# A change to a kernel

A Trainium2 kernel in raw Bass. Each change is traced through the code before it is run; then its result is given, and at the end why.

## The inputs

From the reference program:

~~~python
D_MODEL = 2048
BATCH = 1
SEQ = 256
DEPTH = 2
GRID_W = 64
CTX_LEN = 256
N_EVEN = (DEPTH + 1) // 2
N_ODD = DEPTH // 2
POOL_WINDOWS = (2, 4, 8, 16)
N_POOL = 4
POOL_W = D_MODEL // 2
POOL_GROUP = POOL_W // N_POOL
RWKV_W = D_MODEL // 2
RWKV_HEAD = 64
RWKV_HEADS = RWKV_W // RWKV_HEAD
LORA_W = 64
GN_EPS = 64e-5
ATT_HEADS = 16
HEAD_DIM = D_MODEL // ATT_HEADS
KV_HEADS = 4
GROUP = ATT_HEADS // KV_HEADS
ATT_W = ATT_HEADS * HEAD_DIM
KV_W = KV_HEADS * HEAD_DIM
AXIS_DIM = HEAD_DIM // 2
ROPE_THETA = 10000.0
Q_BLOCK = 128
EV_GATE_W = POOL_W + RWKV_W
EV_IN = POOL_W + 3 * RWKV_W + 4 * LORA_W + EV_GATE_W
EV_SPLITS = (POOL_W, POOL_W + RWKV_W, POOL_W + 2 * RWKV_W, POOL_W + 3 * RWKV_W,
             POOL_W + 3 * RWKV_W + 2 * LORA_W, POOL_W + 3 * RWKV_W + 4 * LORA_W)
OD_IN = ATT_W + 2 * KV_W + ATT_W
DEEPNORM_ALPHA = (2 * DEPTH) ** 0.25
DEEPNORM_BETA = (8 * DEPTH) ** -0.25
DEPTH_2 = 1
N_MEM = 256
D_MIX = D_MODEL
GROUP_W = D_MIX // 4
GLA_HEADS = 4
def setup_inputs(seed=0):
    out = dict(first_inputs(seed))
    for name, value in second_inputs(seed + 1).items():
        if name != "x":
            out[name + "_2"] = value
    return out
def setup_inputs(seed=0):
    import zlib
    import numpy as np
    out = dict(_drawn_inputs(seed))
    spreads = {}
    factors = {'c_ctx': 2.729,
     'mod_b': 8.0,
     'pool_scale': 8.0,
     'rw_mu_lora': 4.712,
     'rw_w2': 8.0,
     'rw_a0': 8.0,
     'rw_k_k': 8.0,
     'rw_k_a': 7.379,
     'rw_gn_g': 8.0,
     'rw_gn_b': 8.0,
     'q_norm_g': 8.0,
     'k_norm_g': 8.0,
     'gla_gk_b_2': 5.535,
     'gla_norm_g_2': 8.0,
     'hy_ffn_b1_2': 8.0,
     'hy_ffn_b2_2': 7.44,
     'hy_sin_freq_2': 8.0,
     'grp_norm_g_2': 4.238,
     'mem_norm_g_2': 8.0,
     'final_norm_g_2': 2.741}
    for name, (base, spread) in spreads.items():
        noise = np.random.default_rng([zlib.crc32(name.encode()), seed]).standard_normal(out[name].shape)
        drawn = base * np.exp(spread * noise) if base else spread * noise
        out[name] = __import__('jax').numpy.asarray(drawn.astype(out[name].dtype))
    for name, factor in factors.items():
        out[name] = (out[name] * factor).astype(out[name].dtype)
    return out
~~~

## The kernel

This version passes the check below. Parts that the changes do not touch are left out, as marked.

~~~python
from contextlib import ExitStack
import numpy as np
import concourse.bass as bass
from concourse import mybir
F32 = mybir.dt.float32
F32R = mybir.dt.float32r
ALU = mybir.AluOpType
ACT = mybir.ActivationFunctionType
AXX = mybir.AxisListType.X
P = 128
D = 2048
KT = D // P
T = 256
SEQ2 = 2 * T
HPS = 8
# ... lines 16 to 22 stand in the diff
PIECE = 2048
ALPHA = 4.0 ** 0.25
C1 = -0.5 * float(np.exp(-0.5))
GN_EPS = 64e-5
# ... lines 27 to 34 left out
def _pack(parts):
    at, cols, off = {}, [], 0
    for name, a in parts:
        a = np.asarray(a, np.float64)
        full = np.zeros((P, a.shape[1]))
        full[: a.shape[0]] = a
        at[name] = (off, a.shape[1])
        cols.append(full)
        off += a.shape[1]
    return np.concatenate(cols, 1).astype(np.float32), at
def constants_main():
    i = np.arange(P)
    same = (i[:, None] // 64) == (i[None, :] // 64)
# ... lines 48 to 51 left out
    scan = np.ones((P, T))
    scan[:, ::64] = 0.0
# ... lines 54 to 67 stand in the diff
    t = np.arange(T)
    rows = []
# ... lines 70 to 72 left out
    return _pack([(f"cnt{g}", r) for g, r in enumerate(rows)])
# ... lines 74 to 80 left out
def _rows(m):
    k = m.shape[0] // P
# ... lines 83 to 106 left out
    tt = pos / np.float32(T)
# ... lines 108 to 136 left out
NVEC = _o
# ... lines 138 to 148 left out
MUL, ADD, SUB, POW = ALU.mult, ALU.add, ALU.subtract, ALU.pow
LAT, CTX = 0, 1
SHIFT, SCALE, GATE = 0, 1, 2
# ... lines 152 to 160 left out
        self.ap, self.at, self.end = ap, base, end
    def take(self, n):
        a, self.at = self.at, self.at + n
# ... lines 164 to 170 left out
    def at(self, *name):
        return self.named.get(name) or self.unknown(name)
# ... lines 173 to 176 left out
    def then_inc(self, sem, n):
        return self
class Eng:
# ... lines 180 to 183 left out
    def n(self, *names, sem=None, by=1):
        s = sem or self.sem
        c = self.table.counts[s] = self.table.counts.get(s, 0) + by
        for name in names:
            self.table.named[name] = (s, c)
        if sem is None:
            self.tail = (s, c)
        return self.table.sems.get(s), by
    def here(self, *name):
        self.table.named[name] = self.tail
    def last(self):
        return self.tail
    def wait_ge(self, sem, count):
        if self.e is not None and self.had.get(sem, 0) < count:
            self.had[sem] = count
            self.e.wait_ge(self.table.sems[sem], count)
    def tt(self, o, a, b, op):
        return Nothing() if self.e is None else self.e.tensor_tensor(o, a, b, op)
    def ts(self, o, a, s1, s2, op0, op1=None):
        if self.e is None:
            return Nothing()
        return self.e.tensor_scalar(o, a, s1, None, op0) if op1 is None else self.e.tensor_scalar(o, a, s1, s2, op0, op1)
    def stt(self, o, a, s, b, op0, op1):
        return Nothing() if self.e is None else self.e.scalar_tensor_tensor(o, a, s, b, op0, op1)
    def cp(self, o, a):
        return Nothing() if self.e is None else self.e.tensor_copy(o, a)
# ... lines 210 to 223 left out
    def act(self, o, a, f, scale=1.0, bias=0.0, accum=None):
        if self.e is None:
            return Nothing()
        if accum is not None:
            return self.e.activation(o, a, f, bias=bias, scale=scale, accum_out=accum)
        return self.e.activation(o, a, f, bias=bias, scale=scale)
    def mm(self, o, l, r, start, stop):
        return Nothing() if self.e is None else self.e.matmul(o, l, r, start=start, stop=stop)
# ... lines 232 to 237 left out
        self.slot, self.use, self.base, self.m, self.n, self.after = slot, use, base, m, n, after
# ... lines 239 to 246 left out
        self.c0, self.kind, self.args, self.bank = c0, kind, args, None
class Blocks:
    def __init__(self, number, piece, off, last, blocks):
        self.number, self.piece, self.off, self.last, self.blocks = number, piece, off, last, blocks
# ... lines 251 to 271 left out
        self.r, self.v, self.kp, self.t1 = (t(256) for _ in range(4))
# ... lines 273 to 277 left out
        self.S = [t(64), t(64)]
        self.dc = t(16)
        o = t(3584)
        q = lambda a: o[:, a:a + 256]
        self.rs, self.sq, self.k, self.lw, self.bc, self.ag, self.kk, self.bb = (q(256 * i) for i in range(8))
        self.BE = o[:, 2048:2560]
        self.E = o[:, 2560:3328]
        self.E3 = [self.E[:, 256 * i:256 * i + 256] for i in range(3)]
        self.E2D = q(3328)
        hc = lambda ap: ap.rearrange("p (h c a n) -> p h c a n", h=2, c=2, a=2)
        self.LR, self.KR = hc(o[:, 0:512]), hc(o[:, 512:1024])
# ... lines 289 to 295 left out
        self.y, self.yc, self.ysq = q(2816), q(3072), q(3328)
# ... lines 297 to 315 left out
def layout(nc, ctx, I, out):
    M = Memory()
    M.I, M.out = I, out
    def sb(name, n):
        return ctx.enter_context(nc.sbuf_tensor(name, [P, n], F32))
    cm_np, cm_at = constants_main()
# ... lines 322 to 324 left out
    M.bank = [ctx.enter_context(nc.psum_tensor(f"bank{i}", [P, 512], F32))[:] for i in range(2)]
    lanes = [ctx.enter_context(nc.psum_tensor(f"lane{i}", [P, 1536], F32))[:] for i in range(2)]
    M.bank += [a[:, 512 * i:512 * i + 512] for a in lanes for i in range(3)]
    M.pair = [a[:, 0:1024].rearrange("p (b n) -> p b n", b=2) for a in lanes]
    M.cm = sb("cm", cm_np.shape[1])[:]
    M.vec = sb("vec", NVEC)[:]
    M.vx = sb("vx", 16)[:]
    M.smod = sb("smod", KT * 32)[:]
# ... lines 333 to 342 stand in the diff
    views = {}
    def R(ap):
        key = ap.offset, ap.shape[1]
# ... lines 346 to 348 left out
    at = lambda o, n: arena[:, o:o + n]
    XR = free_words - 3 * PIECE
# ... lines 351 to 353 left out
    M.R, M.at = R, at
    def C(name, rows=P):
        a, n = cm_at[name]
        return M.cm[0:rows, a:a + n]
    M.C = C
    M.ident, M.nh = C("ident"), C("neghalf")
    M.SI = [M.cm[:, cm_at[f"sc{d}"][0]:cm_at[f"sc{d}"][0] + 128] for d in range(2)]
    M.vcol = lambda name, i: M.vec[:, VEC_AT[name][0] + i:VEC_AT[name][0] + i + 1]
    M.v0 = lambda n, w: M.vec[:, VEC_AT[n][0]:VEC_AT[n][0] + w]
    M.w0h, M.a0h, M.omka, M.ps_h = M.small[:, 0:16], M.small[:, 16:32], M.small[:, 32:40], M.small[:, 48:56]
    M.mv = [M.modv[:, 96 * l:96 * l + 96].rearrange("p (f s) -> p f s", s=2) for l in range(2)]
    M.mb = [M.vec[:, VEC_AT["mod_b"][0] + 48 * l:VEC_AT["mod_b"][0] + 48 * l + 48] for l in range(2)]
# ... lines 366 to 368 left out
    M.modcol = modcol
    sp = Space(arena, 0, free_words)
    M.h0 = Pair("h0", sp.take(KT * SEQ2), sp.take(KT * SEQ2), KT, R)
    M.hT = M.h0.x
    mark_mix = KT * SEQ2 + 8 * SEQ2
    M.mix_r = at(KT * SEQ2, 8 * SEQ2).rearrange("p (k t) -> p k t", k=8)
    M.lora = [sp.take(256).rearrange("p (j n) -> p j n", j=2) for _ in range(2)]
    lraw = sp.take(2 * 516)
    M.tw, M.ta = sp.take(512), sp.take(512)
    seg2 = lambda ap: ap.rearrange("p (s t) -> p s t", s=2)
    M.wd_p, M.ad_p = seg2(lraw[:, 0:516]), seg2(lraw[:, 516:1032])
    M.rkv = [[seg2(sp.take(516)) for _ in range(3)] for _ in range(2)]
    M.sg = [sp.take(512) for _ in range(2)]
    M.o_d = [lraw[:, 0:512], lraw[:, 512:1024]]
    M.lane = [Lane(sp.take), Lane(sp.take)]
    M.stage = [sp.take(512) for _ in range(2)]
    M.spill = nc.dram_tensor("spill", [16, P, 512], F32, kind="Internal").ap()
    M.spill_mix = nc.dram_tensor("spill_mix", [8, P, 512], F32, kind="Internal").ap()
    assert sp.at <= XR, (sp.at, XR)
    M.parts = [(R(at(XR + i * PIECE, PIECE // 2)), R(at(XR + i * PIECE + PIECE // 2, PIECE // 2))) for i in range(3)]
    sp.at = mark_mix
    M.mix_p = sp.take(8 * SEQ2).rearrange("p (k t) -> p k t", k=8)
    M.x_tm = sp.take(4 * D).rearrange("p (t n) -> p t n", t=4)
    mark_pool = sp.at
    M.cpool = sp.take(cp_np.shape[1])
    M.cnt = [M.cpool[:, cp_at[f"cnt{g}"][0]:cp_at[f"cnt{g}"][0] + T].unsqueeze(1).to_broadcast([P, 2, T]) for g in range(4)]
    M.poolw = sp.take(2048).rearrange("p (g k n) -> p g k n", g=4, k=2)
    M.mix = Mixed("mix", [at(mark_mix + k * SEQ2, SEQ2) if k < 8 else at(KT * SEQ2 + (k - 8) * SEQ2, SEQ2) for k in range(KT)],
                  [at(k * SEQ2, SEQ2) for k in range(KT)], R)
    PADW = 272
    M.pads = [sp.take(2 * PADW) for _ in range(8)]
    M.apad = [seg2(a) for a in M.pads]
    M.sums = [[seg2(sp.take(2 * PADW)) for _ in range(2)] for _ in range(2)]
    M.sgp = at(0, 8 * 512).rearrange("p (f t) -> p f t", f=8)
    assert sp.at + 2048 <= XR
    M.pooled = [[seg2(sp.take(512)) for _ in range(2)] for _ in range(2)]
    sp = Space(arena, mark_pool, XR)
    M.gbc = [sp.take(D) for _ in range(2)]
    M.lng, M.lnb = sp.take(D), sp.take(D)
    M.dtmp = sp.take(512)
    lnst = sp.take(128)
    M.lnq = [lnst[:, 32 * tl:32 * tl + 32] for tl in range(4)]
    M.h1l = Pair("h1l", at(0, 4096), at(4096, 4096), KT, R)
    M.h1c = Pair("h1c", at(8192, 4096), at(12288, 4096), KT, R)
    M.xk = M.x_tm[:, 2:4, :]
    sp = Space(arena, XK + 2 * D, XR)
    M.ksb = sp.take(4 * 512).rearrange("p (t n) -> p t n", t=4)
    M.vsb = sp.take(4 * 512).rearrange("p (t n) -> p t n", t=4)
    M.kT = sp.take(4 * 512).rearrange("p (h t) -> p h t", h=4)
    qsb_ = sp.take(2 * D)
    M.qsb = qsb_.rearrange("p (t n) -> p t n", t=2)
    M.rtmp = [sp.take(512) for _ in range(3)]
    M.crope = sp.take(cr_np.shape[1])
    M.rope = lambda nm, tl, x: M.crope[:, cr_at[nm][0] + tl * 64 + 32 * x:cr_at[nm][0] + tl * 64 + 32 * x + 32] \
        .unsqueeze(1).to_broadcast([P, 4, 32])
    M.qg, M.kg = sp.take(P), sp.take(P)
    M.st1 = sp.take(64)
    M.gtmp = [sp.take(T) for _ in range(2)]
    M.gF = Pair("gF", at(8192, 4096), qsb_, KT, R)
    M.qT = at(12288, 4096).rearrange("p (h t) -> p h t", h=16)
    M.pS = [at(16384 + 512 * i, 512) for i in range(4)]
    M.pT = [at(16384 + 2048 + 1024 * i, 1024).rearrange("p (k q) -> p k q", k=4) for i in range(2)]
    M.gb1 = at(XK + 2 * D, D)
    M.lng1, M.lnb1 = at(XK + 3 * D, D), at(XK + 4 * D, D)
    M.hF = Pair("hF", at(0, 4096), at(4096, 4096), KT, R)
    rtm_ = at(RT, 4096)
    M.rtm = rtm_.rearrange("p (t n) -> p t n", t=2)
# ... lines 436 to 440 left out
    M.X_ = X_
    M.xcol = lambda name, tl: cx[:, cx_at[name][0] + tl:cx_at[name][0] + tl + 1]
    mark3 = sp.at
    M.mF = Pair("mF", at(MF, 4096), at(GAP, 4096), KT, R)
    gp = Space(arena, GAP, GAP + 4096)
    M.qk = gp.take(4 * T).rearrange("p (f t) -> p f t", f=4)
    M.vg = gp.take(2 * 1024).rearrange("p (t n) -> p t n", t=2)
# ... lines 448 to 526 left out
def order_of_work():
    order = []
    def step(*s):
        order.append(s)
    fillings = [0] * NBANK
    def bank(turn):
        b = turn.next()
        fillings[b] += 1
        return b, fillings[b] - 1
# ... lines 536 to 547 left out
    pair_turns = [[Turn([2]), Turn([3])], [Turn([5]), Turn([6])]]
# ... lines 549 to 593 left out
    for q in range(4):
# ... lines 595 to 598 left out
        for g, k0, pc in pcs:
# ... lines 600 to 603 left out
            if k0 == KT - 4:
                step("mod_row", 0, g, b)
            next(now, None)
            next(now, None)
            if k0 == KT - 4:
                step("mod_col", 0, g, bank(first_mod))
        drain(now)
        step("h0", q)
    drain(first_blocks(3, [loaded(slot_turn, 12, 4, firsts[0:2]), loaded(slot_turn, 12, 4, firsts[2:6])]))
    step("load_lora", 0)
    def unit(d, hp, seg):
        n = 2 * hp + seg
# ... lines 616 to 666 stand in the diff
        todo = [(l, g, k0) for l, g in [(0, g) for g in range(8, 12)] + [(1, g) for g in range(12)] for k0 in range(0, KT, 4)]
        nxt = None
        for i, (l, g, k0) in enumerate(todo):
# ... lines 670 to 677 left out
            if k0 == KT - 4:
                step("mod_row", l, g, b)
                yield False
                step("mod_col", l, g, bank(mod_turn))
# ... lines 682 to 1060 left out
def sync_program(sp, M, order):
# ... lines 1062 to 1111 left out
    def pool_done():
# ... lines 1113 to 1119 left out
    def rope_load():
# ... lines 1121 to 1162 left out
def tensor_program(pe, M, order):
    at, C, ident = pe.table.at, M.C, M.ident
# ... lines 1165 to 1193 left out
    def mod_col(l, g, b):
# ... lines 1195 to 1217 left out
    def shift(d, n, b):
        hp, seg = divmod(n, 2)
        if n:
            for e in ("dve", "act", "pool"):
                pe.wait_ge(*at("unit_end", d, n - 1, e))
        fresh(b)
        r, cols = slice(64 * d, 64 * d + 64), slice(seg * T, seg * T + T)
        pe.wait_ge(*at("lora", hp))
        pe.wait_ge(*at("tw"))
        pe.wait_ge(*at("ta"))
        bk = M.bank[b[0]]
        pe.mm(bk[:, 0:256], M.lora[hp % 2][r, 0, :], M.tw[r, cols], True, True)
        pe.mm(bk[:, 256:512], M.lora[hp % 2][r, 1, :], M.ta[r, cols], True, True).then_inc(*pe.n(("full", *b)))
    def head_sums(b, sq, sums, name, d, n):
# ... lines 1232 to 1242 stand in the diff
        i.then_inc(*pe.n(("full", *b)))
    def keys(d, n, b):
        pe.wait_ge(*at("kk_rs", d, n))
        spread(M.lane[d], b)
    half = lambda h: slice(64 * h, 64 * h + 64)
    tiles = [(c, x, y) for c in range(2) for x in range(2) for y in range(2)]
    def turn_AV(d, n, b):
        s = M.lane[d]
        turn4(b, [s.AR[:, 0, 0, :], s.AR[:, 1, 0, :], s.v[:, 0:P], s.v[:, P:2 * P]], ("v", d, n), ("A", d, n))
    def P_LR(d, n, bp):
# ... lines 1253 to 1265 left out
    def KR(d, n, h, b):
# ... lines 1267 to 1278 left out
    def double(d, n, i, bp):
# ... lines 1280 to 1305 left out
    def KV(d, n, b):
# ... lines 1307 to 1314 left out
    def turn_BK(d, n, b):
        s = M.lane[d]
        turn4(b, [s.BDf[:, 0:P], s.BDf[:, P:2 * P], s.KDf[:, 0:P], s.KDf[:, P:2 * P]], ("KD", d, n))
    def solve(d, n, b):
# ... lines 1319 to 1327 left out
    def QY(d, n, k, b):
# ... lines 1329 to 1362 left out
    def GH(d, n, bs):
# ... lines 1364 to 1370 left out
    def state(d, n, i, by, bs):
        s, seg = M.lane[d], n % 2
        x = 3 - i if d else i
        Sc = s.S[(seg + i) % 2]
# ... lines 1375 to 1378 left out
        if not (seg == 1 and i == 3):
            if i < 3 - seg:
# ... lines 1381 to 1385 left out
        for h in range(2):
            m = pe.mm(M.bank[by[0]][half(h), 256 + x * 64:256 + x * 64 + 64], Sc[half(h), :], s.Q[half(h), t], False, i == 3)
        m.then_inc(*pe.n(("y_mm", d, n, i)))
    def centre(d, n, by, b):
# ... lines 1390 to 1404 stand in the diff
    def first_done():
        fence("first")
# ... lines 1407 to 1409 left out
    def times_w(u):
# ... lines 1411 to 1417 left out
        for j in range(u.m):
            k = u.k + j
            for b, f in zip(g.banks, g.tiles):
                pair, tl = (("h1c", f) if f < 2 else ("h1l", f - 2)) if g.act == "h1a" else (g.act, f)
                kk = (k + g.rot) % g.kt
                pe.wait_ge(*at(pair, kk))
# ... lines 1424 to 1447 left out
    def pool_done():
# ... lines 1449 to 1456 left out
    def rope_load():
# ... lines 1458 to 1655 left out
def vector_program(v, M, order):
# ... lines 1657 to 1661 left out
    def root(o, a, mul, add, *name):
        v.ts(o, a, mul, add, MUL, ADD).then_inc(*v.n(name))
    def full(b):
        v.wait_ge(*at("full", *b))
    def own():
        v.wait_ge(*v.last())
    def start():
        v.on("dve_even")
        v.zero(M.smod).then_inc(*v.n())
        for i, cv in enumerate(("c", "c_ctx")):
            v.wait_ge(*at("mod_tanh", i))
            v.ts(M.vx, M.vx, 0.5, 0.5, MUL, ADD).then_inc(*v.n())
            own()
            v.tt(M.smv[:, :, i], M.vx, M.v0(cv, 16), MUL).then_inc(*v.n(("mod_s", i), ("modulator",)))
# ... lines 1676 to 1682 stand in the diff
        row_ = M.bank[b[0]][:, 0:8].rearrange("p (f s) -> p f s", s=2)
        if 4 <= g < 8:
            v.stt(o, row_, 1.0, bias, ADD, ADD).then_inc(*v.n(("free", *b), ("mod", l, g)))
        else:
            v.tt(o, row_, bias, ADD).then_inc(*v.n(("free", *b), ("mod", l, g)))
    def h0(q):
        v.wait_ge(*at(f"xT{q}"))
        own()
        for ft in range(4 * q, 4 * q + 4):
            h = M.hT[:, ft, T:2 * T]
            v.ts(h, h, M.modcol(0, SCALE, ft, LAT), M.modcol(0, SHIFT, ft, LAT), MUL, ADD).then_inc(*v.n(("h0_lat", ft)))
        for ft in range(4 * q, 4 * q + 4):
            v.wait_ge(*at("h0_hi", ft))
            v.tt(M.h0.lo[ft], M.hT[:, ft, :], M.h0.hi[ft], SUB).then_inc(*v.n(("h0", q)))
    def ev_split(u):
        hi, lo = M.parts[u.part]
        v.wait_ge(*at("w_hi", u.number))
        v.tt(lo, M.ring[:, u.piece.base + u.off:u.piece.base + u.off + 1024], hi, SUB) \
            .then_inc(*v.n(("w", u.number), *([("emptied", *u.piece.name)] if u.last else [])))
    def lora_shift():
        v.wait_ge(*at("zero_lora"))
        for j, (src, dst) in enumerate(((M.wd_p, M.tw), (M.ad_p, M.ta))):
            v.wait_ge(*at("lora_in", j))
            dv = dst.rearrange("p (s t) -> p s t", s=2)
            for d in range(2):
                r = slice(64 * d, 64 * d + 64)
                u = src[r, :, 1:257]
                nb = src[r, :, 0:256] if d == 0 else src[r, :, 2:258]
                m0 = VEC_AT["mu_lora"][0] + j
                v.tt(dv[r], nb, u, SUB).then_inc(*v.n())
                own()
                v.stt(dv[r], dv[r], M.vec[r, m0:m0 + 1], u, MUL, ADD).then_inc(*v.n(("shifted", j), ("ta",)))
    def gate_in(hp, b):
        v.wait_ge(*at("gate_tanh", hp))
        g = M.sg[hp % 2]
        v.stt(g, g, 1.0, M.bank[b[0]], ADD, MUL).then_inc(*v.n(("free", *b), ("sg", hp)))
    def shift(d, n, b):
        hp, seg = divmod(n, 2)
        s = M.lane[d]
        if n:
# ... lines 1723 to 1741 stand in the diff
        ref, lst = (32, 0) if d else (31, 63)
        v.tt(c4(s.BE[:, 0:256]), bc4, bc4[:, :, ref:ref + 1].to_broadcast([P, 4, 64]), SUB).then_inc(*v.n(("be", d, n)))
        own()
        v.tt(s.BE[:, 256:512], s.BE[:, 0:256], s.lw, SUB).then_inc(*v.n(("er", d, n)))
        dl = s.dc[:, 0:4].unsqueeze(2)
        v.tt(dl, bc4[:, :, lst:lst + 1], bc4[:, :, ref:ref + 1], SUB).then_inc(*v.n())
        own()
        o_, i_ = (slice(1, 4), slice(0, 3)) if d else (slice(0, 3), slice(1, 4))
        v.tt(dl[:, o_], dl[:, o_], bc4[:, i_, ref:ref + 1], ADD).then_inc(*v.n())
# ... lines 1751 to 1784 stand in the diff
        v.tt(s.KDf, s.kp, s.E2D, MUL).then_inc(*v.n(("KD", d, n)))
    def P_LR(d, n, bp):
# ... lines 1787 to 1791 left out
        v.tt(s.Z[0][:, :, :, 2, :].rearrange("p c h n -> p h c n"), by_hc(M.pair[d][:, :, 0:P]),
             M.C(f"lc{d}").unsqueeze(1).unsqueeze(1).to_broadcast([P, 2, 2, 64]), MUL).then_inc(*v.n(("P", d, n, 0)))
        v.tt(s.LR.rearrange("p h c a n -> p h c (a n)"), by_hc(M.pair[d][:, :, P:3 * P]),
             M.SI[d].unsqueeze(1).unsqueeze(1).to_broadcast([P, 2, 2, P]), MUL) \
            .then_inc(*v.n(("free", *bp[0]), ("free", *bp[1]), ("LR", d, n, 0)))
        own()
        v.tt(s.Z[1][:, 0, :, 1, :], s.LR[:, :, 0, 0, :], M.C("i64").unsqueeze(1).to_broadcast([P, 2, 64]), ADD) \
            .then_inc(*v.n(("TT1", d, n)))
    def KR(d, n, h, b):
# ... lines 1801 to 1805 left out
    def double(d, n, i, bp):
# ... lines 1807 to 1817 left out
    def QY(d, n, k, b):
# ... lines 1819 to 1822 left out
    def GH(d, n, bp):
# ... lines 1824 to 1828 left out
    def state(d, n, i, by, bs):
        s, seg = M.lane[d], n % 2
        x = 3 - i if d else i
        if i == 0:
            if seg == 0:
                v.zero(s.S[0]).then_inc(*v.n(("S", d, n, 0)))
            else:
                v.wait_ge(*at("dc", d, n))
                v.wait_ge(*at("S", d, n - 1, 4))
                v.ts(s.S[1], s.S[0], s.dc[:, 4:5], None, MUL).then_inc(*v.n(("S", d, n, 0)))
        if not (seg == 1 and i == 3):
            v.wait_ge(*at("S_mm", d, n, i))
            v.wait_ge(*at("y_mm", d, n, i))
            v.cp(s.S[(seg + i + 1) % 2], M.bank[bs[x % 2][0]][:, P + x // 2 * 64:P + x // 2 * 64 + 64]) \
                .then_inc(*v.n(("S", d, n, i + 1), *([("free", *bs[0]), ("free", *bs[1])] if i == 3 - seg else [])))
    def centre(d, n, by, b):
# ... lines 1845 to 1869 stand in the diff
            v.wait_ge(*at("ev_done"))
            dst = M.mix_r[:, hp, :]
        v.stt(dst, M.o_d[0], 0.5, M.sg[hp % 2], MUL, MUL).then_inc(*v.n(("mixr", hp)))
        v.here("rkv_free", hp, "dve")
        own()
    def first_done():
# ... lines 1876 to 1879 left out
        v.ts(M.ps_h, M.v0("pool_scale", 8), 0.5, None, MUL).then_inc(*v.n(("ps_h",)))
    def split_w(u):
# ... lines 1882 to 1885 left out
        v.tt(lo, src, hi, SUB).then_inc(*v.n(("w", u.number), *([("emptied", *pc.name)] if u.last_half else [])))
# ... lines 1887 to 1928 left out
    def pool_done():
# ... lines 1930 to 1972 left out
    def rope_load():
        v.here("fence", "rope", "dve")
    def norm0(tls):
# ... lines 1976 to 2016 left out
    def hn_square(what, tl, i):
        st = M.hn_stat(what, tl)
# ... lines 2019 to 2109 left out
    def gl_decay(d, hp, i):
# ... lines 2111 to 2117 left out
        st = -1 if d else 1
# ... lines 2119 to 2356 left out
    def ff_gate(b, f, n):
# ... lines 2358 to 2361 left out
        v.stt(M.ff.x[:, c, :], M.ftmp[f % 2], 1.0, M.bank[b[0]][:, 0:T], ADD, MUL).then_inc(*v.n(("free", *b), ("ff_g", c)))
    def ff_up(b, f, n):
# ... lines 2364 to 2366 left out
        v.stt(M.ff.x[:, c, :], M.ff.x[:, c, :], 0.5, M.bank[b[0]][:, 0:T], MUL, MUL).then_inc(*v.n(("free", *b), ("ff_u", c)))
        split("ff", c)
    def finish(tl):
        c, r = M.st2[:, 40 + 2 * tl:41 + 2 * tl], M.st2[:, 41 + 2 * tl:42 + 2 * tl]
        v.wait_ge(*at("sq", "x5", 3, 1))
# ... lines 2372 to 2376 left out
        v.wait_ge(*at("fg"))
        for h in range(2):
# ... lines 2379 to 2385 stand in the diff
        gl_scores, gl_states, gl_out, gl_norm, us_in, uf_in, local_ready, fn_channels, fn_tokens, sc_conv, sc_root, sc_out,
        uh_in, add_x, x3_done, hy_one, hy_two, hy_taps, hy_sides, hy_filter, hy_rows, hy_there, hy_times, hy_back, hy_norm,
# ... lines 2388 to 2391 left out
def scalar_program(a, M, order):
# ... lines 2393 to 2397 left out
    def full(b):
        a.wait_ge(*at("full", *b))
    def own():
        a.wait_ge(*a.last())
    def copied(b, dst, *names, scale=1.0):
        full(b)
        a.act(dst, M.bank[b[0]][:, 0:dst.shape[-1]], ACT.Copy, scale=scale).then_inc(*a.n(("free", *b), *names))
# ... lines 2405 to 2411 left out
    def mod_row(l, g, b):
        copied(b, M.mrows, ("mod_row", l, g))
    def h0(q):
# ... lines 2415 to 2424 left out
    def ev_split(u):
# ... lines 2426 to 2432 left out
    def lora_in(j, b):
        full(b)
        a.wait_ge(*at("zero_lora"))
        a.act((M.wd_p, M.ad_p)[j][:, :, 1:257], seg2(M.bank[b[0]]), ACT.Copy).then_inc(*a.n(("free", *b), ("lora_in", j)))
    def lora_shift():
        a.wait_ge(*at("shifted", 0))
        a.act(M.tw, M.tw, ACT.Tanh).then_inc(*a.n(("tw",)))
    def rkv_in(hp, i, b):
        full(b)
        a.wait_ge(*at("zeros"))
# ... lines 2443 to 2445 left out
        a.act(M.rkv[hp % 2][i][:, :, 1:257], seg2(M.bank[b[0]]), ACT.Copy).then_inc(*a.n(("free", *b), ("rkv", hp, i)))
    def gate_in(hp, b):
        full(b)
        if hp >= 2:
# ... lines 2450 to 2464 stand in the diff
        a.act(s.E3[2], s.BE[:, 0:256], ACT.Exp, scale=-1.0).then_inc(*a.n(("E2", d, n)))
        a.wait_ge(*at("er", d, n))
# ... lines 2467 to 2475 stand in the diff
    def double(d, n, i, bp):
        s = M.lane[d]
        x = slice(0 if i < 4 else 1, 3 if i < 5 else 2)
        full(bp[1])
        a.act(s.Z[(i + 1) % 2][:, 1, :, x, :], M.bank[bp[1][0]][:, 0:384].rearrange("p (h x n) -> p h x n", h=2, x=3)[:, :, x, :],
              ACT.Copy).then_inc(*a.n(("free", *bp[1]), ("ZW", d, n, i + 1)))
    def KV(d, n, b):
        s = M.lane[d]
        full(b)
        a.act(s.X[:, :, :, 64:128], M.bank[b[0]][:, 0:256].rearrange("p (c h n) -> p c h n", c=2, h=2), ACT.Copy) \
            .then_inc(*a.n(("free", *b), ("X0", d, n)))
    def turn_BK(d, n, b):
        copied(b, M.lane[d].BKD, ("BKD", d, n))
    def solve(d, n, b):
        copied(b, M.lane[d].Xf, ("X", d, n))
    def centre(d, n, by, b):
# ... lines 2492 to 2500 stand in the diff
    def spill_out(i, b):
        st = M.stage[i % 2]
        if i >= 2:
            a.wait_ge(*at("spilled", i - 2))
        copied(b, st)
        own()
        a.dma(M.spill[i], st).then_inc(*a.n(("spilled", i), sem=f"spill{i}", by=16))
    def first_done():
# ... lines 2509 to 2530 left out
    def pool_done():
# ... lines 2532 to 2544 left out
    def rope_load():
        a.here("fence", "rope", "act")
    def norm0(tls):
        norm_x(f"ln0_{tls[0]}", [M.x_tm[:, tl, :] for tl in tls], [M.lnq[tl] for tl in tls])
    def h1(name, ft, b):
# ... lines 2550 to 2553 left out
        a.act(p.x[:, ft, :], M.bank[b[0]][:, 0:T], ACT.Identity, scale=M.modcol(1, SCALE, ft, side),
              bias=M.modcol(1, SHIFT, ft, side)).then_inc(*a.n(("h1_even", name, ft)))
# ... lines 2556 to 2582 left out
    def hn_square(what, tl, i):
        buf, st = M.hn_rows(what, tl, i), M.hn_stat(what, tl)
# ... lines 2585 to 2595 left out
    def hn_scale(what, tl, i):
        buf, st = M.hn_rows(what, tl, i), M.hn_stat(what, tl)
# ... lines 2598 to 2694 left out
    def to_mix(what, gain, j, b):
        f0 = {"gla": 0, "fnet": 4, "hyena": 8}[what]
        full(b)
        for i in range(2):
            scale = 1.0 if what == "gla" else M.vcol("grp_g", gain * 4 + j + i)
# ... lines 2700 to 2794 left out
    def x_turned(h, b):
# ... lines 2796 to 2798 left out
        a.act(M.pXT, M.bank[b[0]].rearrange("p (k q) -> p k q", k=2), ACT.Copy).then_inc(*a.n(("free", *b), ("pXT", h)))
    def x_values(h, j, b):
        f = 4 * h + j
        full(b)
        a.act(M.oF.hi[f], M.bank[b[0]][:, 0:T], ACT.Copy).then_inc(*a.n(("hi", "oF", f)))
    def ff_go():
        a.here("ff", "act")
    def ff_gate(b, f, n):
# ... lines 2807 to 2812 left out
        a.act(M.ftmp[f % 2], M.bank[b[0]][:, 0:T], ACT.Tanh, scale=0.5).then_inc(*a.n(("ff_tanh", c)))
    def ff_up(b, f, n):
# ... lines 2815 to 2821 stand in the diff
        fn_channels, fn_tokens, uh_in, add_x, hy_one, hy_two, hy_taps, hy_sides, hy_filter, hy_rows, hy_there, hy_norm,
        mem_done, kf_in, vr_in, kv_done, xq_in, xq_done, x_scores, x_turned, x_values, ff_go, ff_gate, ff_up, fence)}
# ... lines 2824 to 2827 left out
def pool_program(g, M, order):
# ... lines 2829 to 2833 left out
    def power(o, *name):
        g.tt(o, o, M.nh.to_broadcast(list(o.shape)), POW).then_inc(*g.n(name))
    def start():
# ... lines 2837 to 2840 left out
        for par in range(2):
# ... lines 2842 to 2869 stand in the diff
        g.wait_ge(*at("E2", d, n))
        g.wait_ge(*at("dc", d, n))
        g.tt(c4(s.E2D), c4(s.E3[2]), s.dc[:, 0:4].unsqueeze(2).to_broadcast([P, 4, 64]), MUL).then_inc(*g.n(("E2D", d, n)))
    def solve(d, n, b):
        s = M.lane[d]
        g.wait_ge(*at("X", d, n))
        g.wait_ge(*at("dc", d, n))
        g.tt(c4(s.DI), M.C("i64").unsqueeze(1).to_broadcast([P, 4, 64]),
             s.dc[:, 0:4].unsqueeze(2).to_broadcast([P, 4, 64]), MUL).then_inc(*g.n(("DI", d, n)))
# ... lines 2879 to 2885 stand in the diff
    def first_done():
# ... lines 2887 to 2892 left out
        for y in M.sums:
            for z in y:
                g.zero(z).then_inc(*g.n(("pads0",)))
    def pool(ft):
        if ft % 2:
            gr = ft // 2
            g.wait_ge(*at(f"u{ft}"))
            g.wait_ge(*g.last())
            w = POOL_WINDOWS[gr]
            u, (sa, sb) = M.apad[ft], M.sums[1]
            g.tt(sa[:, :, 1:272], u[:, :, 0:271], u[:, :, 1:272], ADD).then_inc(*g.n())
            src, dst, reach, n = sa, sb, 1, 2
# ... lines 2905 to 2920 left out
    def pool_done():
# ... lines 2922 to 2926 left out
    def rope_load():
        g.here("fence", "rope", "pool")
    def norm0(tls):
# ... lines 2930 to 2978 left out
    def sc_conv(f):
        g.wait_ge(*at("sc_y", f))
        g.tt(M.ysq[:, f, :], M.us[:, f, :], M.us[:, f, :], MUL).then_inc(*g.n(("sc_sq", f)))
# ... lines 2982 to 2997 left out
    def finish(tl):
# ... lines 2999 to 3005 stand in the diff
        if s[0] in take:
            take[s[0]](*s[1:])
def program(nc, I, out):
    with ExitStack() as ctx:
# ... lines 3010 to 3016 left out
        table.again({s: ctx.enter_context(nc.semaphore(f"s_{s}")) for s in table.counts})
# ... lines 3018 to 3059 left out
~~~

## The check

Each version is built for the chip and then run in the instruction-level simulator with its race detector on. The run must end, and the outputs must be finite and agree with the reference within bounds. A version can fail by a data race, a semaphore race, a deadlock, NaN or inf, wrong values, a read of memory that it has not written, or a refusal by the build. The simulator fills memory that was never written with NaN and refuses most reads of bytes that still belong to an earlier tile. The race detector takes semaphore waits and drains, with what follows from them, as order. Queue order serves between TensorE's matmuls and transposes, except in the row-tile case below; on another engine it does not order a compute instruction's write after an earlier compute instruction's read, whatever the distance. It also counts as data races, when nothing orders them, two engines on one PSUM bank and 32-partition quadrant, reads included; two matmuls from different row tiles of one tiling mode into one bank and quadrant; and two Pool instructions in which different Q7 cores both read or both write the same 16 partitions, the cores being counted from each operand's start partition. A wait on an engine's compute instruction covers its earlier compute instructions. Most reads of SBUF or PSUM bytes last written under another tensor's name are refused, padding included.

## Change 1, to the kernel above

~~~diff
--- before.py
+++ after.py
@@ -16,7 +16,8 @@
 NBANK = 8
 RING = 3
 LAG = 1
-WT = (1.5, 2.5, 1.5, 2.5, 0.5, 0.5, 0, 0.75, 0.5, 0.5, 1, 1)
+WT = {"shift": 2.5, "kk_sum": 2.5, "decay": 3, "kk_root": 3, "keys": 4, "P_LR": 1, "KR": 0.25, "solve": 0.5, "QY": 0.5,
+      "state": 0.75, "centre": 1.5, "gn_sum": 1.5, "gn_root": 1.5}
 MOD_SHARE = 0.1
 CHORES = (3, 1)
 ATT = (1.3, 1.0, 0.3)
@@ -54,14 +55,15 @@
     return _pack([
         ("ident", np.eye(P)),
         ("ones_bd", same * 1.0),
-        ("mean_bd", same / 64.0),
+        ("head_mean", same[:, 0:P:64] / 64.0),
+        ("cen_bd", np.eye(P) - same / 64.0),
         ("ones", np.ones((P, P))),
         ("i0", same & (lt | eq)), ("s1", same & gt),
         ("sc0", two(lt)), ("ic0", two(lt | eq)), ("lc0", two(gt)),
         ("sc1", two(gt)), ("ic1", two(gt | eq)), ("lc1", two(lt)),
         ("i64", np.concatenate([np.eye(64), np.eye(64)], 0)),
         ("scan", scan),
-        ("neghalf", np.full((P, 1), -0.5)),
+        ("neghalf", np.full((P, 1), -0.5)), ("kk_eps", np.full((P, 1), 1e-12)), ("gn_eps", np.full((P, 1), GN_EPS)),
         ("pick", ((i % 32)[:, None] == np.arange(2)[None, :]) * 1.0),
     ])
 def constants_pool():
@@ -333,10 +335,12 @@
     M.smv = M.smod.rearrange("p (k s) -> p k s", s=32)
     M.mrows = sb("mrows", 512)[:]
     M.modv = sb("modv", 192)[:]
+    M.omu = sb("omu", 48)[:]
+    M.gnb = sb("gnb", 8)[:]
     M.small = sb("small", 64)[:]
     M.st2 = sb("st2", 64)[:]
     M.ring = sb("ring", RING * PIECE)[:]
-    free_words = 53140 - (cm_np.shape[1] + NVEC + 16 + KT * 32 + 512 + 192 + 128 + RING * PIECE)
+    free_words = 53140 - (cm_np.shape[1] + NVEC + 16 + KT * 32 + 512 + 192 + 56 + 128 + RING * PIECE)
     free_words = free_words // 8 * 8
     arena_at = (nc.sbuf_base + 31) // 32 * 32
     arena = sb("arena", free_words)
@@ -616,51 +620,50 @@
         t = unit_turns[d]
         pair = lambda: [bank(p) for p in pair_turns[d]]
         step("shift", d, n, bank(t))
-        yield WT[0]
-        step("decay", d, n)
-        yield WT[1]
+        yield WT["shift"]
         b = bank(t)
         step("kk_sum", d, n, b)
-        yield WT[2]
+        yield WT["kk_sum"]
+        step("decay", d, n)
+        yield WT["decay"]
         step("kk_root", d, n, b)
-        yield WT[2]
+        yield WT["kk_root"]
         step("keys", d, n, b)
-        yield WT[3]
+        yield WT["keys"]
         step("turn_AV", d, n, bank(t))
-        yield WT[4]
         step("P_LR", d, n, pair())
-        yield WT[4]
+        yield WT["P_LR"]
         b = bank(t)
         for h in range(2):
             step("KR", d, n, h, b)
-            yield WT[5]
+            yield WT["KR"]
         for i in range(6):
             step("double", d, n, i, pair())
-            yield WT[7]
+            yield 0
             if i < 2:
                 step(("KV", "turn_BK")[i], d, n, bank(t))
-                yield WT[6]
         step("solve", d, n, bank(t))
-        yield WT[8]
+        yield WT["solve"]
         by, bs = bank(t), pair()
         step("QY", d, n, 0, by)
         step("GH", d, n, bs)
-        yield WT[8]
+        yield 0
         step("QY", d, n, 1, by)
-        yield WT[8]
+        yield WT["QY"]
         step("QY", d, n, 2, by)
         for i in range(4):
             step("state", d, n, i, by, bs)
-            yield WT[9]
-        step("centre", d, n, by, bank(t))
-        yield WT[10]
+            yield WT["state"]
         b = bank(t)
-        step("gn_sum", d, n, b)
-        yield WT[2]
-        step("gn_root", d, n, b)
-        yield WT[2]
-        step("read_out", d, n, b)
-        yield WT[11]
+        step("centre", d, n, by, b)
+        yield WT["centre"]
+        b2 = bank(pair_turns[d][0])
+        step("gn_sum", d, n, b2)
+        yield WT["gn_sum"]
+        step("gn_root", d, n, b2)
+        yield WT["gn_root"]
+        step("read_out", d, n, b, b2)
+        yield 0
     made, combined = [0], [-1]
     ring_ev, ring_mod = Turn([0, 1]), Turn([2])
     def modulations():
@@ -1232,11 +1235,11 @@
         fresh(b)
         q = M.bank[b[0]][:, 508:512]
         for c in range(2):
-            i = pe.mm(q[:, 2 * c:2 * c + 2], sq[:, c * P:c * P + P], sums[:, 0:P:64], True, True)
+            i = pe.mm(q[:, 2 * c:2 * c + 2], sq[:, c * P:c * P + P], sums, True, True)
         i.then_inc(*pe.n((name, d, n)))
     def kk_sum(d, n, b):
         pe.wait_ge(*at("kk_sq", d, n))
-        head_sums(b, M.lane[d].sq, C("ones_bd"), "kk_sum", d, n)
+        head_sums(b, M.lane[d].sq, C("ones_bd")[:, 0:P:64], "kk_sum", d, n)
     def spread(s, b):
         for c in range(2):
             i = pe.mm(M.bank[b[0]][:, c * P:c * P + P], s.rs[:, c * P:c * P + P], ident, True, True)
@@ -1390,15 +1393,15 @@
         s = M.lane[d]
         fresh(b)
         pe.wait_ge(*at("y", d, n))
-        pe.mm(M.bank[b[0]][:, 0:256], C("mean_bd"), s.y, True, True)
+        pe.mm(M.bank[b[0]][:, 0:256], C("cen_bd"), s.y, True, True)
         pe.wait_ge(*at("rk", d, n))
         pe.mm(M.bank[b[0]][:, 256:512], C("ones_bd"), s.t1, True, True).then_inc(*pe.n(("full", *b)))
     def gn_sum(d, n, b):
         pe.wait_ge(*at("gn_sq", d, n))
-        head_sums(b, M.lane[d].ysq, C("mean_bd"), "gn_sum", d, n)
-    def read_out(d, n, b):
+        head_sums(b, M.lane[d].ysq, C("head_mean"), "gn_sum", d, n)
+    def read_out(d, n, b, b2):
         pe.wait_ge(*at("gn_rs", d, n))
-        spread(M.lane[d], b)
+        spread(M.lane[d], b2)
         pe.here("unit_end", d, n, "pe")
     def combine(hp):
         pe.here("rkv_free", hp, "pe")
@@ -1676,7 +1679,9 @@
         v.wait_ge(*at("vec"))
         v.ts(M.w0h, M.v0("w0", 16), 0.5, None, MUL).then_inc(*v.n())
         v.ts(M.a0h, M.v0("a0", 16), 0.5, None, MUL).then_inc(*v.n())
-        v.ts(M.omka, M.v0("k_a", 8), -1.0, 1.0, MUL, ADD).then_inc(*v.n(("derived",)))
+        v.ts(M.omka, M.v0("k_a", 8), -1.0, 1.0, MUL, ADD).then_inc(*v.n())
+        v.ts(M.omu, M.v0("mu", 48), -1.0, 1.0, MUL, ADD).then_inc(*v.n())
+        v.tt(M.gnb, M.v0("gn_b", 16)[:, 0:8], M.v0("gn_b", 16)[:, 8:16], ADD).then_inc(*v.n(("derived",)))
     def mod_col(l, g, b):
         full(b)
         o, bias = M.mv[l][:, 4 * g:4 * g + 4, :], M.mb[l][:, 4 * g:4 * g + 4].unsqueeze(2).to_broadcast([P, 4, 2])
@@ -1723,19 +1728,15 @@
             for e in ("act", "pool", "pe"):
                 v.wait_ge(*at("unit_end", d, n - 1, e))
         own()
-        for i, nm in enumerate("rkv"):
-            v.wait_ge(*at("sub", d, n, i))
-            v.stt((s.r, s.k, s.v)[i], s.E3[i], M.vcol("mu", (d * 3 + i) * 8 + hp), M.rkv[hp % 2][i][:, seg, 1:257], MUL, ADD) \
-                .then_inc(*v.n((nm, d, n)))
+        for i in (1, 0, 2):
+            src = M.rkv[hp % 2][i]
+            nb = src[:, seg, 0:256] if d == 0 else src[:, seg, 2:258]
+            v.wait_ge(*at("kept", d, n, i))
+            v.stt((s.r, s.k, s.v)[i], nb, M.vcol("mu", (d * 3 + i) * 8 + hp), s.E3[i], MUL, ADD).then_inc(*v.n(("rkv"[i], d, n)))
     def decay(d, n):
         s = M.lane[d]
+        st = -1 if d else 1
         v.wait_ge(*at("lw", d, n))
-        v.ts(s.lw, s.lw, C1, C1, MUL, ADD).then_inc(*v.n())
-        lw = v.last()
-        v.wait_ge(*at("ag_in", d, n))
-        v.ts(s.ag, s.ag, 0.5, 0.5, MUL, ADD).then_inc(*v.n(("ag", d, n)))
-        st = -1 if d else 1
-        v.wait_ge(*lw)
         v.scan(s.bc[:, ::st], M.C("scan"), s.lw[:, ::st]).then_inc(*v.n())
         own()
         bc4 = c4(s.bc)
@@ -1751,34 +1752,21 @@
         own()
         first = 3 if d else 0
         v.cp(s.dc[:, 4:5], bc4[:, first, ref:ref + 1]).then_inc(*v.n(("dc_in", d, n)))
-    def kk_sum(d, n, b):
-        s = M.lane[d]
-        v.wait_ge(*at("k", d, n))
-        v.ts(s.kk, s.k, M.vcol("k_k", n // 2), None, MUL).then_inc(*v.n(("kk_raw", d, n)))
-    def head_root(d, n, b, eps, name):
-        s = M.lane[d]
-        v.wait_ge(*at(name + "_sum", d, n))
-        own()
-        v.ts(s.dc[:, 8:12], M.bank[b[0]][:, 508:512], eps, None, ADD).then_inc(*v.n((name + "_in", d, n)))
-        v.wait_ge(*at(name + "_pow", d, n))
-        v.cp(s.rs.rearrange("p (x n) -> p x n", x=4), s.dc[:, 8:12].unsqueeze(2).to_broadcast([P, 4, 64])) \
-            .then_inc(*v.n((name + "_rs", d, n)))
-    def kk_root(d, n, b):
-        head_root(d, n, b, 1e-12, "kk")
     def keys(d, n, b):
         s, hp = M.lane[d], n // 2
-        full(b)
-        v.tt(s.kk, s.kk, M.bank[b[0]][:, 0:256], MUL).then_inc(*v.n(("free", *b), ("kk", d, n)))
-        own()
-        v.tt(s.bb, s.kk, s.ag, MUL).then_inc(*v.n(("bb", d, n)))
+        v.wait_ge(*at("ag", d, n))
         v.ts(s.t1, s.ag, M.vcol("k_a", hp), M.omka[:, hp:hp + 1], MUL, ADD).then_inc(*v.n())
         own()
         v.tt(s.kp, s.k, s.t1, MUL).then_inc(*v.n(("kp", d, n)))
+        full(b)
+        v.stt(s.kk, s.k, M.vcol("k_k", hp), M.bank[b[0]][:, 0:256], MUL, MUL).then_inc(*v.n(("free", *b), ("kk", d, n)))
+        own()
         v.wait_ge(*at("E", d, n))
         v.stt(s.AR[:, :, 0, :], c2(s.kk), -1.0, c2(s.E3[1]), MUL, MUL).then_inc(*v.n(("A", d, n)))
+        v.tt(s.bb, s.kk, s.ag, MUL).then_inc(*v.n(("bb", d, n)))
+        own()
         v.wait_ge(*at("E2", d, n))
         v.tt(s.B, s.bb, s.E3[2], MUL).then_inc(*v.n(("B", d, n)))
-        v.wait_ge(*at("kp", d, n))
         v.tt(s.K, s.kp, s.E3[2], MUL).then_inc(*v.n(("K", d, n)))
         v.wait_ge(*at("E2D", d, n))
         v.tt(s.BDf, s.bb, s.E2D, MUL).then_inc(*v.n(("BD", d, n)))
@@ -1845,25 +1833,23 @@
         s, hp = M.lane[d], n // 2
         v.wait_ge(*at("kp", d, n))
         v.stt(s.t1, s.r, M.vcol("r_k", hp), s.kp, MUL, MUL).then_inc(*v.n(("rk", d, n)))
-        full(b)
-        v.wait_ge(*at("y", d, n))
-        v.tt(s.yc, s.y, M.bank[b[0]][:, 0:256], SUB).then_inc(*v.n(("yc", d, n)))
-        v.tt(s.t1, M.bank[b[0]][:, 256:512], s.v, MUL).then_inc(*v.n(("free", *b), ("bonus", d, n)))
-    def gn_root(d, n, b):
-        head_root(d, n, b, GN_EPS, "gn")
-    def read_out(d, n, b):
+    def gn_root(d, n, b2):
+        s = M.lane[d]
+        v.wait_ge(*at("gn_sq", d, n))
+        v.tt(s.t1, M.bank[4 + 3 * d][:, 256:512], s.v, MUL).then_inc(*v.n(("bonus", d, n)))
+    def read_out(d, n, b, b2):
         s, (hp, seg) = M.lane[d], divmod(n, 2)
-        full(b)
+        full(b2)
+        v.cp(s.yc, M.bank[b2[0]][:, 0:256]).then_inc(*v.n(("free", *b2)))
+        own()
         v.tt(s.yc, s.yc, M.bank[b[0]][:, 0:256], MUL).then_inc(*v.n(("free", *b)))
         own()
-        v.ts(s.yc, s.yc, M.vcol("gn_g", d * 8 + hp), M.vcol("gn_b", d * 8 + hp), MUL, ADD).then_inc(*v.n())
-        own()
-        v.tt(M.o_d[d][:, seg * T:seg * T + T], s.yc, s.t1, ADD).then_inc(*v.n(("o", d, n)))
+        v.stt(M.o_d[d][:, seg * T:seg * T + T], s.yc, M.vcol("gn_g", d * 8 + hp), s.t1, MUL, ADD).then_inc(*v.n(("o", d, n)))
         v.here("unit_end", d, n, "dve")
     def combine(hp):
         for d in range(2):
             v.wait_ge(*at("o", d, 2 * hp + 1))
-        v.tt(M.o_d[0], M.o_d[0], M.o_d[1], ADD).then_inc(*v.n())
+        v.stt(M.o_d[0], M.o_d[0], M.gnb[:, hp:hp + 1], M.o_d[1], ADD, ADD).then_inc(*v.n())
         own()
         dst = M.sg[hp % 2]
         if hp == HPS - 1:
@@ -2379,7 +2365,7 @@
             c_ = slice(1024 * h, 1024 * h + 1024)
             v.stt(M.xk[:, tl, c_], M.xk[:, tl, c_], r, M.fg[:, c_], MUL, MUL).then_inc(*v.n(("result", tl, h)))
     take = {f.__name__: f for f in (
-        start, mod_col, h0, ev_split, lora_shift, gate_in, shift, decay, kk_sum, kk_root, keys, P_LR, KR, double, QY, GH, state, centre,
+        start, mod_col, h0, ev_split, lora_shift, gate_in, shift, decay, keys, P_LR, KR, double, QY, GH, state, centre,
         gn_root, read_out, combine, first_done, split_w, split, pool, pool_mix, pool_done, gate_diag, add_first, rope_load,
         norm0, h1, h1_done, to_q, to_k, to_v, k_rows, v_rows, q_rows, hn_square, hn_gain, hn_turn, hn_turned, hn_done, scores,
         values, gate_heads, add_second, attended, norm1, rms, rms_turned, vg_in, gla_ready, gl_gate, gl_decay, gl_keys,
@@ -2450,15 +2436,34 @@
             a.wait_ge(*at("mix_out", hp - 2))
         a.act(M.sg[hp % 2], M.bank[b[0]], ACT.Tanh, scale=0.5).then_inc(*a.n(("gate_tanh", hp)))
     def shift(d, n, b):
-        s, w = M.lane[d], d * 8 + n // 2
+        s, hp, w = M.lane[d], n // 2, d * 8 + n // 2
         if n:
             for e in ("dve", "pool", "pe"):
                 a.wait_ge(*at("unit_end", d, n - 1, e))
-        full(b)
         a.wait_ge(*at("derived"))
-        a.act(s.lw, M.bank[b[0]][:, 0:256], ACT.Tanh, scale=0.5, bias=M.w0h[:, w:w + 1]).then_inc(*a.n(("lw", d, n)))
-        a.act(s.ag, M.bank[b[0]][:, 256:512], ACT.Tanh, scale=0.5, bias=M.a0h[:, w:w + 1]) \
-            .then_inc(*a.n(("free", *b), ("ag_in", d, n)))
+        for i in (1, 0, 2):
+            m = (d * 3 + i) * 8 + hp
+            a.wait_ge(*at("rkv", hp, i))
+            a.act(s.E3[i], M.rkv[hp % 2][i][:, n % 2, 1:257], ACT.Copy, scale=M.omu[:, m:m + 1]).then_inc(*a.n(("kept", d, n, i)))
+        full(b)
+        a.act(s.lw, M.bank[b[0]][:, 0:256], ACT.Tanh, scale=0.5, bias=M.w0h[:, w:w + 1]).then_inc(*a.n())
+        tanh = a.last()
+        a.act(s.ag, M.bank[b[0]][:, 256:512], ACT.Tanh, scale=0.5, bias=M.a0h[:, w:w + 1]).then_inc(*a.n(("free", *b)))
+        a.wait_ge(*tanh)
+        a.act(s.lw, s.lw, ACT.Copy, scale=C1, bias=C1).then_inc(*a.n(("lw", d, n)))
+    def kk_sum(d, n, b):
+        s = M.lane[d]
+        a.wait_ge(*at("k", d, n))
+        a.act(s.sq, s.k, ACT.Square, scale=M.vcol("k_k", n // 2)).then_inc(*a.n(("kk_sq", d, n)))
+        own()
+        a.act(s.ag, s.ag, ACT.Copy, scale=0.5, bias=0.5).then_inc(*a.n(("ag", d, n)))
+    def head_root(d, n, b, name):
+        a.wait_ge(*at(name + "_sum", d, n))
+        a.act(M.lane[d].dc[:, 8:12], M.bank[b[0]][:, 508:512], ACT.Identity, bias=M.C(name + "_eps")).then_inc(*a.n((name + "_in", d, n)))
+    def kk_root(d, n, b):
+        head_root(d, n, b, "kk")
+    def gn_root(d, n, b):
+        head_root(d, n, b, "gn")
     def decay(d, n):
         s = M.lane[d]
         a.wait_ge(*at("be", d, n))
@@ -2467,9 +2472,17 @@
         a.act(s.E[:, 0:512], s.BE, ACT.Exp).then_inc(*a.n(("E", d, n)))
         a.wait_ge(*at("dc_in", d, n))
         a.act(s.dc[:, 0:5], s.dc[:, 0:5], ACT.Exp).then_inc(*a.n(("dc", d, n)))
+    def widen(d, n, name):
+        s = M.lane[d]
+        a.wait_ge(*at(name + "_pow", d, n))
+        a.act(s.rs.rearrange("p (x n) -> p x n", x=4), s.dc[:, 8:12].unsqueeze(2).to_broadcast([P, 4, 64]), ACT.Copy) \
+            .then_inc(*a.n((name + "_rs", d, n)))
+    def keys(d, n, b):
+        widen(d, n, "kk")
     def turn_AV(d, n, b):
         s = M.lane[d]
         chn = lambda ap: ap.rearrange("p (c h n) -> p c h n", c=2, h=2)
+        a.wait_ge(*at("bb", d, n))
         full(b)
         a.act(s.X[:, :, :, 0:64], chn(M.bank[b[0]][:, 0:256]), ACT.Copy).then_inc(*a.n(("XA", d, n)))
         a.act(s.Vt, chn(M.bank[b[0]][:, 256:512]), ACT.Copy).then_inc(*a.n(("free", *b), ("Vt", d, n)))
@@ -2492,9 +2505,10 @@
         s = M.lane[d]
         a.wait_ge(*at("y_mm", d, n, 3))
         a.act(s.y, M.bank[by[0]][:, 256:512], ACT.Copy).then_inc(*a.n(("free", *by), ("y", d, n)))
-        a.wait_ge(*at("yc", d, n))
-        a.act(s.ysq, s.yc, ACT.Square).then_inc(*a.n(("gn_sq", d, n)))
-    def read_out(d, n, b):
+        full(b)
+        a.act(s.ysq, M.bank[b[0]][:, 0:256], ACT.Square).then_inc(*a.n(("gn_sq", d, n)))
+    def read_out(d, n, b, b2):
+        widen(d, n, "gn")
         a.here("unit_end", d, n, "act")
     def combine(hp):
         a.here("rkv_free", hp, "act")
@@ -2815,7 +2829,7 @@
         c = 4 * n + f
         split("ff", c, ("ff_u", c))
     take = {f.__name__: f for f in (
-        start, mod_row, h0, ev_split, lora_in, lora_shift, rkv_in, gate_in, shift, decay, turn_AV, double, KV, turn_BK, solve, centre, read_out,
+        start, mod_row, h0, ev_split, lora_in, lora_shift, rkv_in, gate_in, shift, kk_sum, kk_root, keys, gn_root, decay, turn_AV, double, KV, turn_BK, solve, centre, read_out,
         combine, spill_out, first_done, split_w, pool, pool_done, gate_row, rope_load, norm0, h1, h1_done, to_q, to_k, to_v,
         k_rows, v_rows, q_rows, hn_square, hn_scale, k_turned, q_turned, scores, p_turned, gate_heads, attended, norm1, rms,
         rms_turned, lr_in, lr_turned, qk_in, vg_in, gla_ready, gl_gate, gl_decay, gl_scores, gl_norm, to_mix, us_in, uf_in,
@@ -2842,28 +2856,15 @@
             for p in M.rkv[par]:
                 g.zero(p[:, :, 0:1]).then_inc(*g.n())
                 g.zero(p[:, :, 257:258]).then_inc(*g.n(("zeros",)))
-    def shift(d, n, b):
-        hp, seg = divmod(n, 2)
-        s = M.lane[d]
-        if n:
-            for e in ("dve", "act", "pe"):
-                g.wait_ge(*at("unit_end", d, n - 1, e))
-        g.wait_ge(*at("rkv", hp, 2))
-        g.wait_ge(*at("zeros"))
-        for i in range(3):
-            src = M.rkv[hp % 2][i]
-            nb = src[:, seg, 0:256] if d == 0 else src[:, seg, 2:258]
-            g.tt(s.E3[i], nb, src[:, seg, 1:257], SUB).then_inc(*g.n(("sub", d, n, i)))
-    def kk_sum(d, n, b):
-        s = M.lane[d]
-        g.wait_ge(*at("kk_raw", d, n))
-        g.tt(s.sq, s.kk, s.kk, MUL).then_inc(*g.n(("kk_sq", d, n)))
     def kk_root(d, n, b):
         g.wait_ge(*at("cm"))
         g.wait_ge(*at("kk_in", d, n))
         power(M.lane[d].dc[:, 8:12], "kk_pow", d, n)
     def keys(d, n, b):
         s = M.lane[d]
+        if n:
+            for e in ("dve", "act", "pe"):
+                g.wait_ge(*at("unit_end", d, n - 1, e))
         g.wait_ge(*at("E", d, n))
         g.wait_ge(*at("r", d, n))
         g.tt(s.AR[:, :, 1, :], c2(s.r), c2(s.E3[0]), MUL).then_inc(*g.n(("R", d, n)))
@@ -2879,7 +2880,7 @@
     def gn_root(d, n, b):
         g.wait_ge(*at("gn_in", d, n))
         power(M.lane[d].dc[:, 8:12], "gn_pow", d, n)
-    def read_out(d, n, b):
+    def read_out(d, n, b, b2):
         g.here("unit_end", d, n, "pool")
     def combine(hp):
         g.here("rkv_free", hp, "pool")
@@ -2999,7 +3000,7 @@
         g.wait_ge(*at("fin_in", tl))
         power(M.st2[:, 41 + 2 * tl:42 + 2 * tl], "fin_pow", tl)
     take = {f.__name__: f for f in (
-        start, shift, kk_sum, kk_root, keys, solve, gn_root, read_out, combine, first_done, pool, pool_done, rope_load, norm0,
+        start, kk_root, keys, solve, gn_root, read_out, combine, first_done, pool, pool_done, rope_load, norm0,
         h1_done, hn_square, hn_turn, attended, norm1, rms, load_mix, gl_gate, gl_norm, local_ready, fn_tokens, sc_conv,
         sc_root, hy_times, hy_norm, finish, fence)}
     for s in order:
~~~

### Trace

1. Hunks, in order.
- `WT` becomes a dict of yields.
- Constants: `mean_bd` (128 columns) becomes `head_mean` (2) plus `cen_bd` (128), and `kk_eps` and `gn_eps` are added.
- Layout: `omu` [P,48], `gnb` [P,8], arena 56 words smaller.
- Unit order: `kk_sum` goes before `decay`; gn sums go to `b2 = bank(pair_turns[d][0])`; `read_out` takes `b, b2`.
- PE: `head_sums`, `centre` and `read_out` take new operands or banks.
- DVE: `omu` and `gnb` are derived; the token shift is split; `kk_sum` and the roots go; `keys`, `centre`, `gn_root`, `read_out` and `combine` are rewritten.
- ACT gains `kept`, the lw and ag affines, `kk_sum`, `head_root` and `widen`.
- Pool loses `shift` and `kk_sum`, and `keys` gets the unit_end waits.
- The `take` lists follow.

2. Space. cm grows by 2+128+1+1-128 = 4 words, and 56 more are declared, so the arena shrinks by about 60 words, with rounding to 8. `omu` is 192 bytes and `gnb` 32, both whole multiples of 32. The lane sizes are partly left out, so `assert sp.at <= XR` cannot be totalled; growth is 240 bytes.

3. Token shift values. Before: u + mu(nb-u). After: ACT writes E3[i] = u*(1-mu) and DVE computes nb*mu + E3[i]. `m = (d*3+i)*8+hp` runs 0..47, and `omu` has 48 columns. The sum is the same.

4. The removed Pool `shift` carried `rkv`, `zeros` and three unit_end waits. Can DVE read padding column 0 or 257 before it is zeroed? DVE waits for `kept`; ACT's `kept` comes after its wait on `rkv`, and `rkv_in` waits for `zeros` before it writes. The chain Pool zero, ACT, `kept`, DVE holds for i = 1, 0, 2. ACT also waits for `derived`, now on the `gnb` instruction, which covers `omu` and follows `at("vec")`.

5. E3 reuse. For n = 1, ACT waits for unit_end of dve, pool and pe before writing E3. The old contents at 2816 and 3072 (`y`, `yc`) have PE and DVE as readers, all covered. ACT's own earlier write of `y` was consumed by PE. Later Exp over E3[2] waits for `be`, a DVE instruction after the three stt reads, so those reads are finished. E3[0] and E3[1] are behind `er` as well.

6. Reuse of rkv two heads later: ACT's `kept` reads precede DVE's stt through a wait, and DVE's tail is `rkv_free`. The list in `rkv_in` is left out; DVE read rkv before the change too, so its place there is not new.

7. lw and ag. Tanh goes into lw, then tanh into ag (frees bank), then `a.wait_ge(*tanh)` and C1*lw + C1, as before. For ag, `own()` in `kk_sum` waits for kk_sq, which is later than the ag tanh on the same engine, so reading ag in place is ordered. DVE's scan waits for `lw`, and `keys` waits for `ag`.

8. kk norm. ACT squares k*k_k into `sq` after `k`; PE reads it after `kk_sq` and fills 508:512 of bank 4 or 7. ACT adds 1e-12 into dc[8:12], Pool takes the power, ACT widens into `rs`, and PE spreads after `kk_rs`. PE's overwrite of the bank therefore follows ACT's read of it. `kk_eps` lies in cm; PE used cm for these sums before ACT's wait passes. Is dc[8:12] rewritten by ACT while its own `widen` from unit n-1 still reads? `gn_rs` is awaited by PE, and ACT's shift waits for unit_end pe. For the gn half, the kk widen precedes PE's keys, hence `gn_sum`.

9. DVE `keys`. t1, own, kp, then `full(b)` and kk = k*k_k*bank with a single PSUM tensor operand, legal since VectorE may take only one from PSUM, as the Trainium skill's PSUM page states. `own()` covers kk before A and bb; a second `own()` covers bb before B. K reads kp, covered by the first. The t1 write against unit n-1's read of t1 is covered by `own()` in shift.

10. bb now comes after A. PE `turn_AV` waits for A and v only, so of ACT's writes of X and Vt the one of X over ag could overtake bb. The overlay lines are left out, but the added `a.wait_ge(*at("bb", d, n))` precedes both writes. Later stages go through PE waits on K and B products and are unchanged.

11. Pool `keys` at n = 0 needs no prior unit; at n = 1 and 15 it waits for dve, act and pe. `kk_root` on Pool runs earlier, yet only after `kk_in`, which ACT issued behind its own unit_end waits.

12. Banks at the end of a unit. `by` = 4; ACT's copy to y frees it; `centre` `fresh(b)` refills 4 with (I - mean)y and the bonus sum. `cen_bd` is symmetric, so lhsT.T changes nothing. ACT squares 0:256 after full; DVE waits for `gn_sq`, then reads `M.bank[4 + 3 * d][:, 256:512]`. Is that b's bank? Pairs are 2,3 and 5,6, so the remaining lane banks are 4 and 7; the `unit_turns` line is left out. ACT and DVE reads of the bank are ordered by gn_sq. `t1` is overwritten only after PE consumed it, because full(b) precedes the square.

13. `b2` is bank 2 or 5. `head_sums` calls `fresh(b)`; the previous filling (GH) is freed by DVE at i = 3 for seg 0 and i = 2 for seg 1. ACT reads 508:512 there, Pool powers, ACT widens, and PE spreads on 0:256 after `gn_rs`. DVE copies bank b2 to yc and frees it, own, multiplies by bank b and frees it. No two engines meet on either bank. `head_mean` is 2 columns wide, as `q[:, 2c:2c+2]` needs.

14. `yc` is written by DVE only at read_out, after E3[2]'s readers are long done behind full(b2). `rs` is written by ACT over the old LR space; PE's products from LR led to y, and `gn_pow` follows those.

15. Bias. Per direction o = yc*g + t1; `combine` adds gnb = gn_b[0:8] + gn_b[8:16] at column hp once for both. The result equals the old sum.

16. Cycles. ACT order is shift, kk_sum, decay, kk_root, keys; DVE order is shift, decay, keys. `be` needs lw, kk_root needs kk_sq through PE, and DVE keys needs ag, E2D and full(b). Each wait points to an earlier step or, inside `keys`, runs Pool pow (kk_root), ACT widen, PE spread, DVE. No cycle appears, and bank fillings are numbered in that same order.

17. Operands. Copy with an immediate bias C1, and Copy with a [P,1] scale, fit `out = func(scale * in + bias)`; the Trainium skill's ScalarE page allows immediates or per-partition pointers. Whether another line still names `mean_bd` is not visible.

18. No fault follows from the printed lines. The riskiest new access is DVE's hard-coded bank 4 + 3d read, closed against ACT by `v.wait_ge(*at("gn_sq", d, n))` and against PE's next filling by the free in `read_out`. The late bb is closed by ACT's new wait. A pass is expected; the remaining risk is in left-out layout and uses.

Verdict before the run: it passes the check (chance of passing: 83 in 100).

### Result

The version passed the check. It also gave the right result on a Trainium2 chip.

## Why change 1 passed

A near version failed with a data race:

~~~text
RaceCondition: Single-core race (core 0)
WRITE(arena) without proper synchronization with prior op READ(arena) which is DVE instruction #98, but this WRITE is only synchronized with DVE instructions through #97.
Prior Instruction I-1411 : DVE TensorTensor out=[dt.float32@arena_set+27824:[[43696, 128], [1, 256]]] in=[dt.float32@arena_set+27568:[[43696, 128], [1, 256]], dt.float32@arena_set+27312:[[43696, 128], [1, 256]]] op=AluOpType.mult  update:S[s_dve_even]++1
[cut]
~~~

From that version to this one:

~~~diff
--- before.py
+++ after.py
@@ -2483,4 +2483,5 @@
         s = M.lane[d]
         chn = lambda ap: ap.rearrange("p (c h n) -> p c h n", c=2, h=2)
+        a.wait_ge(*at("bb", d, n))
         full(b)
         a.act(s.X[:, :, :, 0:64], chn(M.bank[b[0]][:, 0:256]), ACT.Copy).then_inc(*a.n(("XA", d, n)))
~~~

The easiest place to break was the lane scratch in `keys` and `turn_AV`. Before the change DVE issued `bb` ahead of `A`, so PE's wait on `A`, followed by ACT's `full(b)`, also covered the reads of `s.kk` and `s.ag`. The change issues `v.tt(s.bb, s.kk, s.ag, MUL)` just after `A`. PE's turn needs `A` and `v`, so its `full` then says nothing about `bb`.

The near version lacks only `a.wait_ge(*at("bb", d, n))`. Its message names a DVE mult with output at 27824 and inputs at 27568 and 27312. These are 256 words apart in turn, matching `bb`, `kk` and `ag` in `q(256 * i)`. It is DVE #98, and the write was synchronised only through #97, which fits `A`. The message cuts off the writer; likely it is ACT's copy into `s.X` in `turn_AV`, whose overlay lines are left out. With the added wait, ACT writes neither `s.X` nor `s.Vt` before `bb` has completed.

The deciding rule is the checker's: a wait on an engine's compute instruction covers that instruction and the engine's earlier compute instructions, never a later one. The message's "only synchronized with DVE instructions through #97" applies it. This version passed the simulator, and the chip run gave the right result. The near version on a chip: not run.

The trace in hindsight. The forecast was right. Step 10 decided it: it saw that `bb` now follows `A`, that PE's turn does not cover it, and that the new ACT wait closes the gap. The near run confirms that hazard.

Step 16 is false in "Each wait points to an earlier step or, inside `keys`": DVE `shift` waits for `kept`, which ACT sets in the same step, and Pool `kk_root` waits for `kk_in` of its own step.

Step 18 ranked the bank read `4 + 3 * d` first; the near run shows the `bb` wait to be load-bearing. Steps 2, 6, 10, 12 and 17 rested partly on left-out lines: the pass settles the arena fit, the `rkv_in` waits, the bank choice and any leftover `mean_bd` use.

To carry over. When a change moves an instruction that reads shared scratch behind the one whose semaphore later writers rely on, check that each writer over that scratch now waits for the moved instruction. A wait on the earlier one does not cover it.
